# A change to a kernel

A Trainium2 kernel in raw Bass. Each change is traced through the code before it is run; then its result is given, and at the end why.

## The inputs

From the reference program:

~~~python
D_MODEL = 1024
BATCH = 1
SEQ = 256
DEPTH = 2
GRID_W = 64
N_META = 16
HEAD_DIM = 64
N_Q_HEADS = D_MODEL // HEAD_DIM
N_KV_HEADS = 4
GROUP = N_Q_HEADS // N_KV_HEADS
QKV_WIDTH = (N_Q_HEADS + 2 * N_KV_HEADS) * HEAD_DIM
Q_BLOCK = 128
ROPE_AXIS = HEAD_DIM // 2
ROPE_THETA = 10000.0
D_RNN = D_MODEL
N_RG_BLOCKS = 4
RG_BW = D_RNN // N_RG_BLOCKS
CONV_W = 4
CONV_LEFT = 2
RG_C = 8.0
D_FF = 2816
N_ATTN = (DEPTH + 1) // 2
N_REC = DEPTH // 2
NORM_EPS = 1e-6
kernel_name = "hybrid_gqa_rglru_macaron_encoder"
_drawn_inputs = setup_inputs
def setup_inputs(seed: int = 0) -> dict:
    key = jax.random.key(seed)
    ks = jax.random.split(key, 20)
    nrm = lambda k, shape, fan_in: jax.random.normal(k, shape, jnp.float32) * (fan_in ** -0.5)
    a0 = jax.random.uniform(ks[14], (N_REC, 2, D_RNN), jnp.float32, 0.9, 0.999)
    return {
        "x": jax.random.normal(ks[0], (BATCH, SEQ, D_MODEL), jnp.float32),
        "meta_tokens": jax.random.normal(ks[1], (N_META, D_MODEL), jnp.float32),
        "norm_gains": 1.0 + 0.05 * jax.random.normal(ks[2], (DEPTH, 6, D_MODEL), jnp.float32),
        "ffn_w_in": nrm(ks[3], (DEPTH, 2, D_MODEL, 2 * D_FF), D_MODEL),
        "ffn_w_out": nrm(ks[4], (DEPTH, 2, D_FF, D_MODEL), D_FF),
        "attn_w_qkv": nrm(ks[5], (N_ATTN, D_MODEL, QKV_WIDTH), D_MODEL),
        "attn_q_gain": 1.0 + 0.05 * jax.random.normal(ks[6], (N_ATTN, HEAD_DIM), jnp.float32),
        "attn_k_gain": 1.0 + 0.05 * jax.random.normal(ks[7], (N_ATTN, HEAD_DIM), jnp.float32),
        "attn_w_o": nrm(ks[8], (N_ATTN, N_Q_HEADS * HEAD_DIM, D_MODEL), N_Q_HEADS * HEAD_DIM),
        "rec_w_in": nrm(ks[9], (N_REC, D_MODEL, 2 * D_RNN), D_MODEL),
        "rec_conv_w": nrm(ks[10], (N_REC, CONV_W, D_RNN), CONV_W),
        "rec_conv_b": 0.01 * jax.random.normal(ks[11], (N_REC, D_RNN), jnp.float32),
        "rec_gate_w": nrm(ks[12], (N_REC, 2, 2, N_RG_BLOCKS, RG_BW, RG_BW), RG_BW),
        "rec_gate_b": 0.01 * jax.random.normal(ks[13], (N_REC, 2, 2, D_RNN), jnp.float32),
        "rec_lambda": jnp.log(a0) - jnp.log1p(-a0),
        "rec_w_out": nrm(ks[15], (N_REC, D_RNN, D_MODEL), D_RNN),
    }
def setup_inputs(seed=0):
    import zlib
    import numpy as np
    out = dict(_drawn_inputs(seed))
    spreads = {}
    factors = {'rec_conv_b': 4.296, 'rec_gate_b': 34.252}
    for name, (base, spread) in spreads.items():
        noise = np.random.default_rng([zlib.crc32(name.encode()), seed]).standard_normal(out[name].shape)
        drawn = base * np.exp(spread * noise) if base else spread * noise
        out[name] = __import__('jax').numpy.asarray(drawn.astype(out[name].dtype))
    for name, factor in factors.items():
        out[name] = (out[name] * factor).astype(out[name].dtype)
    return out
~~~

## The kernel

This version passes the check below. Parts that the changes do not touch are left out, as marked.

~~~python
from contextlib import ExitStack
import numpy as np
import concourse.bass as bass
from concourse import mybir
ALU = mybir.AluOpType
ACT = mybir.ActivationFunctionType
F32 = mybir.dt.float32
F32R = mybir.dt.float32r
AX_X = mybir.AxisListType.X
P = 128
D = 1024
KC = D // P
SEQ = 256
META = 16
L = SEQ + META
FF = 2816
FC = FF // P
# ... lines 18 to 24 left out
CONVW = 4
CONVL = 2
NB = 4
# ... lines 28 to 31 left out
WEIGHT_SLOTS = 4
UNIT_TILES = 16
# ... lines 34 to 44 left out
U_FFN = [0, U_WO + 4, U_WO + 4 + FFN_UNITS, 0]
U_REC = U_FFN[2] + FFN_UNITS
REC_ORDER = ["x0", "x1", "x2", "x3", "g0", "g1", "e0", "e1", "g2", "g3", "e2", "e3"]
U_ROUT = U_REC + len(REC_ORDER)
U_FFN[3] = U_ROUT + 4
LAST_K = (4, 4, 4, 4, 4, 2)
U_LAST = U_FFN[3] + FFN_IN_UNITS
UNITS = U_LAST + 2 * len(LAST_K)
# ... lines 53 to 58 stand in the diff
VB = 90
C_ID, C_ONES, C_BONES, C_ROT, C_COS, C_SIN = 0, P, P + 1, P + 3, 2 * P + 3, 2 * P + 3 + L
C_N = 2 * P + 3 + 2 * L
NPROJ = 6
# ... lines 63 to 114 left out
def build(nc, x, meta, gains, ffn_in, ffn_out, w_qkv, q_gain, k_gain, w_o, rec_in, conv_w, conv_b,
          gate_w, gate_b, lam, rec_out, consts, out):
    ctx = ExitStack()
    with ctx:
        def sb(name, shape, dt=F32):
            return ctx.enter_context(nc.sbuf_tensor(name, shape, dt))
        def sem(name):
            return ctx.enter_context(nc.semaphore(name))
        h = sb("h", [P, KC, L])
        with nc.sbuf_tensor("rout_x", [P, 2, KC * L], F32) as rout_x:
            pass
        xh, xl = sb("xh", [P, KC, L], F32R), sb("xl", [P, KC, L], F32R)
        raw = sb("raw", [P, WEIGHT_SLOTS, UNIT_TILES * P])
# ... lines 128 to 133 left out
        vec_b = sb("vec_b", [P, VB])
        with nc.sbuf_tensor("split_room", [P, 4, L], F32), nc.sbuf_tensor("split_b", [P, 2, 2, L], F32R) as split_b:
            pass
        tmp = sb("tmp", [P, 8, L])
        pad = sb("pad", [P, 2, L + 4])
        sqb = sb("sqb", [P, 2, L])
        acc = sb("acc", [P, L])
# ... lines 141 to 144 left out
        root = sb("root", [P, L])
# ... lines 146 to 161 left out
        with nc.sbuf_tensor("split_a", [P, 2, 2, L], F32R) as split_a:
            pass
        prow = sb("prow", [P, 4, L])
        with nc.sbuf_tensor("ah", [P, FC, L], F32R) as ah, nc.sbuf_tensor("al", [P, FC, L], F32R) as al:
            pass
        with nc.sbuf_tensor("tok_in", [P, 3, D], F32) as tok_in, nc.sbuf_tensor("vrow", [96, 2, P], F32) as vrow:
            pass
        with nc.sbuf_tensor("qt", [P, QT_N, L], F32) as qt, nc.sbuf_tensor("kd", [P, NKV, L], F32) as kd, \
                nc.sbuf_tensor("vt", [KT, 3, NKV * HD], F32) as vt, nc.sbuf_tensor("pt", [KT, 2, 2, 2, 3, L], F32) as pt:
            pass
        with nc.sbuf_tensor("xc", [P, NB, 2, L], F32) as xc, nc.sbuf_tensor("gr", [P, BLOCKS_HELD, 2, 2, L], F32) as gr, \
                nc.sbuf_tensor("gi", [P, BLOCKS_HELD, 2, 2, L], F32) as gi, nc.sbuf_tensor("gw", [P, BLOCKS_HELD, 2, 2, L], F32) as gw:
# ... lines 174 to 203 left out
                return (a, slice(0, 2 * P)), (a - META, slice(2 * P, L))
            return ((a, slice(0, L)),)
        h_tok, y_tok = (v[:, :, :].rearrange("p c l -> p (c l)")[:, 0:2 * D].rearrange("p (t c) -> p t c", t=2) for v in (mg, tmp))
        last_gain = prow[:, :, :].rearrange("p c l -> p (c l)")[:, 0:D]
        junk = pad[:, :, :].rearrange("p c l -> p (c l)")[:, 0:D // 2]
        gates_used = sem("gates_used")
        xc_rounded, xc_split = sem("conv_rounded"), sem("conv_split")
        s_in, s_vec = sem("gains_landed"), sem("vectors_landed")
        table_loaded, warm_set = sem("table_loaded"), sem("warm_set")
        s_rope = sem("rotary_tables_landed")
        s_xin = sem("tokens_landed")
        quarter_landed = [sem(f"first_unit_quarter{i}_landed") for i in range(2)]
        landed = [sem(f"landed{i}") for i in range(WEIGHT_SLOTS)]
        wh_ready, w_ready, out_unit_used = sem("wh_ready"), sem("w_ready"), sem("out_unit_used")
        vecs_t, x_trans = sem("vecs_transposed"), sem("x_transposed")
        lam_a, lam_v = sem("lambda_act"), sem("lambda_dve")
        h_ready, xh_ready, x_ready = sem("h_ready"), sem("xh_ready"), sem("x_ready")
        hsq_ready, hacc_step, pre_sum, pre_root, rc_ready, r_spread, r_ready = (sem(n) for n in (
            "hsq_ready", "hacc_step", "pre_sum", "pre_root", "rc_ready", "r_spread", "r_ready"))
        gu_done, gate_scaled, silu_done, up_scaled, a_full, ah_ready, a_ready = (sem(n) for n in (
            "gu_done", "gate_scaled", "silu_done", "up_scaled", "a_full", "ah_ready", "a_ready"))
        proj_done, sq_ready, mg_ready, acc_step, post_sum, post_root, h_scaled, hacc_set, root_inverted, h_restored = (sem(n) for n in (
            "proj_done", "sq_ready", "mg_ready", "acc_step", "post_sum", "post_root", "h_scaled", "hacc_set", "root_inverted", "h_restored"))
        qk_done, q_squared, q_gained, q_sum, q_step, q_root, q_rot, q_partner, q_cos, q_sin, q_roped, q_spread, q_final = (sem(n) for n in (
            "qk_done", "q_squared", "q_gained", "q_sum", "q_step", "q_root", "q_rot", "q_partner", "q_cos", "q_sin", "q_roped", "q_spread", "q_final"))
        v_done, rsq_ready, v_ready, k_dup = (sem(n) for n in ("v_done", "rsq_ready", "v_ready", "k_dup"))
        s_done, nmax_ready, p_exp, p_inv, p_norm, t_done, pt_ready, pv_done, oh_ready, o_ready = (sem(n) for n in (
            "s_done", "nmax_ready", "p_exp", "p_inv", "p_norm", "t_done", "pt_ready", "pv_done", "oh_ready", "o_ready"))
        xr_done, pad_zero, xr_scaled, conv_step = (sem(n) for n in ("xr_done", "pad_zero", "xr_scaled", "conv_step"))
        rout_landed = [sem(f"rout_landed{i}") for i in range(4)]
        g_done, sig_done, exp_done, tanh_done, rec_step, root_done, ix_done, b_done, scan_done, ysum_done = (sem(n) for n in (
            "g_done", "sig_done", "exp_done", "tanh_done", "rec_step", "root_done", "ix_done", "b_done", "scan_done", "ysum_done"))
        rout_rounded, rout_split, rout_used, y_rounded, y_split = (sem(n) for n in (
            "rout_rounded", "rout_split", "rout_used", "y_rounded", "y_split"))
        e_done, e_scaled, gelu_done, y_full = (sem(n) for n in ("e_done", "e_scaled", "gelu_done", "y_full"))
        s_out, s_gain = sem("out_stored"), sem("last_gain_landed")
        h_turned, h_turned_copied = sem("h_turned"), sem("h_turned_copied")
        last_unit_used, y_done, y_squared, y_sum, y_root, y_gained = (sem(n) for n in (
            "last_unit_used", "y_done", "y_squared", "y_sum", "y_root", "y_gained"))
        y_factor, out_ready = sem("y_factor"), [sem("out_ready0"), sem("out_ready1")]
        vec_ready = sem("vec_ready")
        mg_rounded, mg_split, first_rounded, first_split = (sem(n) for n in ("first_mg_rounded", "first_mg_split", "first_h_rounded", "first_h_split"))
        norm_q_sum, norm_q_root, norm_q_ready, shift_ready, rest_doubled = (sem(n) for n in (
            "norm_q_sum", "norm_q_root", "norm_q_ready", "shift_ready", "rest_doubled"))
        s_vin, wh_half, w_half = (sem(n) for n in ("norm_gains_landed", "wh_half", "w_half"))
# ... lines 249 to 259 left out
        ROUT_W = (raw[:, ROUT_SLOTS[0], :], raw[:, ROUT_SLOTS[1], :], rout_x[:, 0, 0:UNIT_TILES * P], rout_x[:, 1, 0:UNIT_TILES * P])
        ROUT_BANKS = (2, 3, 4, 5)
        def rout_dst(c):
            o = (L - META) * (c // 4)
            return bank[ROUT_BANKS[c % 4]][:, o:o + L - META]
        FFN_OF_PROJ = {0: 0, 2: 1, 3: 2, 5: 3}
        X_OF_FFN = (0, 2, 3, 5)
# ... lines 267 to 270 left out
        PROJ_T0 = [META if n >= 4 else 0 for n in range(NPROJ)]
        FFN_T0 = [0, 0, 0, META]
        ACC = 9
# ... lines 274 to 280 left out
                     "e0": bank[4:6], "e1": bank[0:2], "e2": bank[4:6], "e3": bank[0:2]}
        GATE_BANKS = (bank[6], bank[7], bank[2], bank[3])
# ... lines 283 to 288 stand in the diff
        def y_parts(n):
            hi, lo = (ah[:, 0:2], ah[:, 2:4]) if n == 0 else (split_a[:, 0], split_a[:, 1])
            return hi[:, :, PROJ_T0[4]:L], lo[:, :, PROJ_T0[4]:L]
        block = ctx.enter_context(nc.Block())
        @block.sync
        def _(sp):
            def load(u, it, kn, src):
                if u >= WEIGHT_SLOTS:
                    sp.wait_ge(w_ready, u - WEIGHT_SLOTS + 1 + WEIGHT_SLOTS * it)
                dst = raw[:, slot(u), 0:kn * 256].rearrange("p (k c) -> p k c", k=kn)
                sp.dma_start(dst, src).then_inc(landed[slot(u)], 16)
            def ffn(n):
                u0 = U_FFN[n]
                vin = ffn_in[n // 2, n % 2].rearrange("(k p) c -> p k c", p=P)
                vout = ffn_out[n // 2, n % 2].rearrange("(k p) c -> p k c", p=P)
                def pair(u, it, col):
# ... lines 305 to 313 stand in the diff
                    pair(u0, 0, 0)
                    pair(u0 + 2, 0, 256)
                if n == 0:
                    vectors()
                with sp.Fori(0, 4) as it:
                    pair(u0 + 4, it, 512 * it + 512)
                    pair(u0 + 6, it, 512 * it + 768)
                pair(u0 + 20, 0, 2560)
# ... lines 322 to 324 left out
                with sp.Fori(0, 4) as it:
                    k0 = 0
                    for j, kn in enumerate(OUT_K):
                        load(u0 + FFN_IN_UNITS + j, it, kn, vout[:, k0:k0 + kn, bass.ds(256 * it, 256)])
                        k0 += kn
            def last_out(vout):
                sp.wait_ge(gu_done, 3 * FC + 1)
                sp.dma_start(last_gain, gains[1, 5:6, :].broadcast_to([P, D])).then_inc(s_gain, 16)
                for half in range(2):
                    for j, kn in enumerate(LAST_K):
                        u = U_LAST + len(LAST_K) * half + j
                        sp.wait_ge(w_ready, u - WEIGHT_SLOTS + 1)
                        dst = raw[:, slot(u), 0:kn * 512].rearrange("p (k c) -> p k c", k=kn)
                        sp.dma_start(dst, vout[:, 4 * j:4 * j + kn, 512 * half:512 * half + 512]).then_inc(landed[slot(u)], 16)
            def vectors():
                sp.dma_start(vrow[V_CONVW:V_CONVB, 1, :], conv_w.rearrange("j (c p) -> (j c) p", p=P)).then_inc(s_vec, 16)
                sp.dma_start(vrow[V_CONVB:V_GATEB, 1, :], conv_b.rearrange("(c p) -> c p", p=P)).then_inc(s_vec, 16)
                sp.dma_start(vrow[V_GATEB:V_LAM, 1, :], gate_b.rearrange("d g (c p) -> (d g c) p", p=P)).then_inc(s_vec, 16)
                sp.dma_start(vrow[V_LAM:V_QG, 1, :], lam.rearrange("d (c p) -> (d c) p", p=P)).then_inc(s_vec, 16)
                for row, gain in ((V_QG, q_gain), (V_KG, k_gain)):
                    sp.dma_start(vrow[row:row + 1, 1, :].rearrange("a (n p) -> a n p", n=2),
                                 gain.rearrange("(a b p) -> a b p", a=1, b=1).broadcast_to([1, 2, HD])).then_inc(s_vec, 16)
                sp.dma_start(cst[:, C_ROT:C_N], consts[:, C_ROT:C_N]).then_inc(s_rope, 16)
            sp.dma_start(tok_in[META:TT, 0, :], x[0:TT - META, :]).then_inc(s_xin, 16)
            sp.dma_start(tok_in[0:TT, 1, :], x[TT - META:2 * TT - META, :]).then_inc(s_xin, 16)
            sp.dma_start(tok_in[0:L - 2 * TT, 2, :], x[2 * TT - META:SEQ, :]).then_inc(s_xin, 16)
# ... lines 351 to 360 left out
            for j, what in enumerate(REC_ORDER):
                n, u = int(what[1]), U_REC + j
                sp.wait_ge(w_ready, u - WEIGHT_SLOTS + 1)
                if what[0] == "g":
                    dst = raw[:, slot(u), :].rearrange("p (g k c) -> p g k c", g=4, k=2)
                    for g in range(4):
                        sp.dma_start(dst[:, g], gate_w[g // 2, g % 2, n].rearrange("(k p) c -> p k c", p=P)).then_inc(landed[slot(u)], 16)
                else:
                    c0 = (D if what[0] == "x" else 0) + 256 * n
                    dst = raw[:, slot(u), :].rearrange("p (k c) -> p k c", k=KC)
                    sp.dma_start(dst, v[:, :, c0:c0 + 256]).then_inc(landed[slot(u)], 16)
            v = rec_out.rearrange("(k p) c -> p k c", p=P)
            vin = ffn_in[1, 1].rearrange("(k p) c -> p k c", p=P)
            def out_weights(j):
                sp.dma_start(ROUT_W[j].rearrange("p (k c) -> p k c", k=2), v[:, 2 * j:2 * j + 2, :]).then_inc(rout_landed[j], 16)
            def next_input(j, col):
                u = U_FFN[3] + j
                sp.dma_start(raw[:, slot(u), :].rearrange("p (k c) -> p k c", k=KC), vin[:, :, col:col + 256]).then_inc(landed[slot(u)], 16)
            sp.wait_ge(g_done, 8 * 3)
            out_weights(0)
            sp.wait_ge(g_done, 8 * 4)
            out_weights(1)
            sp.wait_ge(w_ready, U_REC + REC_ORDER.index("e2") + 1)
            next_input(2, 256)
            sp.wait_ge(w_ready, U_REC + REC_ORDER.index("e3") + 1)
            next_input(3, FF + 256)
            sp.wait_ge(rout_split, 1)
            next_input(0, 0)
            sp.wait_ge(e_done, KC)
            out_weights(2)
            out_weights(3)
            sp.wait_ge(rout_split, 2)
            next_input(1, FF)
            ffn(3)
            for t in range(2):
                for half in range(2):
                    cols = slice(D // 2 * half, D // 2 * (half + 1))
                    sp.wait_ge(out_ready[t], half + 1)
                    sp.dma_start(out[t * P:(t + 1) * P, cols], h_tok[:, t, cols]).then_inc(s_out, 16)
            sp.wait_ge(s_out, 16 * 4)
        @block.tensor
        def _(pe):
# ... lines 403 to 424 left out
            def chunk(tiles, k, norm, t0, done=None):
# ... lines 426 to 430 left out
                if done is not None and k == KC - 1:
                    pe.wait_ge(x_ready, ready)
                    for dst, u, tile in tiles:
                        product(dst, u, tile, xh[:, k, t0:L], xl[:, k, t0:L], False, True).then_inc(done, 1)
# ... lines 435 to 439 left out
                pe.wait_ge(x_ready, ready)
                return [pe.matmul(dst, wh[:, slot(u), tile * P:(tile + 1) * P], xl[:, k, t0:L], start=False, stop=k == KC - 1)
                        for dst, u, tile in tiles]
            def first_tiles(tiles):
                ready = {0: (w_half, 1), 2: (w_half, 2), 4: (w_ready, 1)}
                for half in range(2):
# ... lines 446 to 454 left out
                    for k in ks:
                        pe.wait_ge(x_ready, k + 1)
# ... lines 457 to 476 left out
            def ffn(n):
                u0, f0, x0, t0, pj = U_FFN[n], n * FC, X_OF_FFN[n] * KC, FFN_T0[n], X_OF_FFN[n]
# ... lines 479 to 552 left out
                def group(g, it, banks, check):
                    k0 = 0
# ... lines 555 to 806 left out
            def exact(dst, w, x, first, last):
                n = x.shape[-1] // 2
                for half in range(2):
                    cols = slice(half * n, half * n + n)
                    done = pe.matmul(dst[:, cols], w, x[:, cols], start=first and half == 0, stop=last, skip_group_check=True)
# ... lines 812 to 914 left out
        def _(act):
# ... lines 916 to 920 left out
            def x_high(n, c):
# ... lines 922 to 924 left out
                act.activation(xh[:, c, t0:L], h[:, c, t0:L], ACT.Copy, scale=vec_a[:, g:g + 1]).then_inc(xh_ready, 1)
            def h_square(n, c):
                t0 = PROJ_T0[n - 1] if n else 0
                act.activation(tmp[:, c, t0:L], h[:, c, t0:L], ACT.Square).then_inc(hsq_ready, 1)
            def mg_first(pj):
                t0, g = PROJ_T0[pj], GAIN(*PRE_GAIN[pj + 1], 0)
                act.wait_ge(mg_ready, 8 * pj + 1)
                act.activation(mg_hi[:, t0:L], mg[:, 0, t0:L], ACT.Copy, scale=vec_a[:, g:g + 1]).then_inc(mg_rounded, 1)
            def make_x(n):
                t0, g = PROJ_T0[n - 1], GAIN(*PRE_GAIN[n], 0)
                act.wait_ge(h_scaled, 8 * (n - 1) + 1)
                act.activation(first_hi[:, t0:L], h[:, 0, t0:L], ACT.Copy, scale=vec_a[:, g:g + 1]).then_inc(first_rounded, 1)
# ... lines 937 to 941 left out
            def split_half(u, i):
                act.wait_ge(landed[slot(u)], landed_at[u])
                cols = slice(i * KC * P, (i + 1) * KC * P)
                return act.activation(wh[:, slot(u), cols], raw[:, slot(u), cols], ACT.Copy)
            def root_of_h(n):
                act.wait_ge(pre_sum, n + 1)
                act.activation(rc_pre[:, :], SUM_PRE[0:KT, SC:SC + 3], ACT.Sqrt, bias=0.0 if n else EPS).then_inc(pre_root, 1)
            def square_tile(pj, m, b, it=0):
# ... lines 950 to 953 left out
                act.wait_ge(acc_step, ACC * pj + m + 1 + 2 * it)
                act.activation(sqb[:, m % 2, t0:L], bank[b][:, t0:L], ACT.Square).then_inc(sq_ready, 1)
                if isinstance(it, int):
                    act.activation(mg[:, m, t0:L], bank[b][:, t0:L], ACT.Copy, scale=gains_of[:, g:g + 1]).then_inc(mg_ready, 1)
                else:
                    act.activation(mg[:, bass.ds(2 * it + m, 1), t0:L].rearrange("p a l -> p (a l)"), bank[b][:, t0:L],
                                   ACT.Copy, scale=gains_of[:, bass.ds(2 * it + g, 1)]).then_inc(mg_ready, 1)
            def root_of_projection(pj):
                a = PROJ_T0[pj]
                act.wait_ge(post_sum, pj + 1)
                if pj:
                    act.wait_ge(h_restored, 8 * pj)
                act.activation(root[:, a:L], SUM_POST[:, a:L], ACT.Sqrt, bias=EPS).then_inc(post_root, 1)
                act.wait_ge(post_root, pj + 1)
                act.wait_ge(pre_sum, pj + 1)
                act.activation(hacc[:, a:L], root[:, a:L], ACT.Square, scale=EPS_SCALE).then_inc(hacc_set, 1)
# ... lines 970 to 975 left out
            def lambda_exponents():
                act.wait_ge(vec_ready, 3)
                act.activation(small[:, 0, :], vec_b[:, V_LAM:V_QG], ACT.Abs).then_inc(lam_a, 1)
                act.wait_ge(lam_a, 1)
                act.activation(small[:, 1, :], small[:, 0, :], ACT.Exp, scale=-1.0).then_inc(lam_a, 1)
            def ffn(n, after):
                u0, f0, t0, pj = U_FFN[n], n * FC, FFN_T0[n], X_OF_FFN[n]
# ... lines 983 to 1046 left out
                def next_unit(g, j, it, freed):
                    if g < 3:
                        high(u0 + FFN_IN_UNITS + 4 * g + j + 4, it, OUT_K[j], freed)
                    elif after:
                        high(u0 + FFN_UNITS + j, 0, KC, freed)
# ... lines 1052 to 1059 left out
            def copy_h(i):
                t, half = divmod(i, 2)
                act.wait_ge(h_turned, i + 1)
                act.wait_ge(root_inverted, 5)
                act.activation(h_tok[:, t, 512 * half:512 * half + 512], bank[6][:, :], ACT.Copy, scale=root_tok[:, t:t + 1]).then_inc(h_turned_copied, 1)
            def last_out():
# ... lines 1066 to 1068 left out
                def squares(half, t):
# ... lines 1070 to 1072 left out
                    act.activation(junk, last_bank(half, t)[:, :], ACT.Square, accum_out=ysq[:, t, half:half + 1]).then_inc(y_squared, 1)
# ... lines 1074 to 1078 left out
                for t in range(2):
                    squares(1, t)
                    act.wait_ge(y_sum, t + 1)
                    act.wait_ge(y_squared, 3 + t)
# ... lines 1083 to 1092 stand in the diff
            def attention():
                def squared(t):
                    act.wait_ge(qk_done, t + 1)
# ... lines 1096 to 1098 left out
                    for a, cols in row_parts(t) if t >= KT_N else ((t % 2 * L, slice(0, L)),):
                        last = act.activation(qs_row[:, a:a + cols.stop - cols.start], qk_bank(t)[:, cols], ACT.Square)
# ... lines 1101 to 1106 left out
                    act.activation(qp[:, t % 2, :], qk_bank(t)[:, 0:L], ACT.Copy, scale=qg[:, g:g + 1]).then_inc(q_gained, 1)
                def partners(t):
                    act.wait_ge(q_gained, t + 1)
                    act.wait_ge(q_roped, t - 1)
                    for a in range(0, P, HD):
                        for b, c in ((a, a + HD // 2), (a + HD // 2, a)):
                            last = act.activation(pad[b:b + HD // 2, t % 2, 0:L], qp[c:c + HD // 2, t % 2, :], ACT.Copy)
                    last.then_inc(q_partner, 1)
                def root(t):
# ... lines 1116 to 1121 left out
                    act.activation(v, v, ACT.Sqrt, bias=EPS).then_inc(q_root, 1)
# ... lines 1123 to 1155 left out
                def exponents(s):
# ... lines 1157 to 1159 left out
                    for e, a in enumerate(range(first_tile(s), first_tile(s + 1))):
                        act.activation(prow[:, 2 * (s % 2) + e, :], SCORE[s % 2][:, e, 0:L], ACT.Exp,
                                       scale=hq[:, factor_column(a):factor_column(a) + 1], bias=shift[:, a:a + 1],
# ... lines 1163 to 1187 left out
                        exponents(s + 2)
                high(U_WO + 3, 0)
                load_table(ACT.Sqrt)
# ... lines 1191 to 1196 stand in the diff
                    act.activation(conv_parts(n)[0], xc[:, n], ACT.Copy).then_inc(xc_rounded, 1)
                def gates(n, part=range(8)):
                    if n >= BLOCKS_HELD:
                        act.wait_ge(scan_done, 4 * (n - BLOCKS_HELD) + 4)
                    for o in (8 * n + i for i in part):
# ... lines 1202 to 1205 left out
                        act.activation(dst, GATE_BANKS[o % 4][:, 0:L], ACT.Sigmoid, bias=vec_b[:, v:v + 1]).then_inc(sig_done, 1)
                def tangents(n):
# ... lines 1208 to 1210 left out
                    for d in range(2):
                        for i in range(2):
                            act.activation(gw[:, n % BLOCKS_HELD, d, i, :], gr[:, n % BLOCKS_HELD, d, i, :], ACT.Tanh,
                                           scale=c4[:, d, 2 * n + i:2 * n + i + 1]).then_inc(tanh_done, 1)
                def exponents(n):
                    for d in range(2):
                        for i in range(2):
                            v = gr[:, n % BLOCKS_HELD, d, i, :]
                            act.activation(v, v, ACT.Exp, scale=c8[:, d, 2 * n + i:2 * n + i + 1]).then_inc(exp_done, 1)
# ... lines 1220 to 1224 left out
                def gelu(n):
                    act.wait_ge(e_scaled, 2 * n + 2)
                    v = mg[:, 2 * n:2 * n + 2, PROJ_T0[4]:L]
# ... lines 1228 to 1231 left out
                def y_high(n):
                    act.wait_ge(y_full, n + 1)
                    act.activation(y_parts(n)[0], ys[:, 2 * n:2 * n + 2, PROJ_T0[4]:L], ACT.Copy).then_inc(y_rounded, 1)
                unit_high("x3", None, 1)
                root_of_h(4)
# ... lines 1237 to 1244 stand in the diff
                gates(0, range(4, 8))
                tangents(0)
                gates(1)
# ... lines 1248 to 1279 left out
                high(U_FFN[3] + 1, 0, KC, (rout_used, 2))
            def recurrent_out():
                t0 = PROJ_T0[4]
# ... lines 1283 to 1290 stand in the diff
                split_half(U_FFN[3] + 2, 0)
# ... lines 1292 to 1297 stand in the diff
            def take_h(c):
                act.wait_ge(x_trans, c + 1)
                act.wait_ge(h_ready, c)
                act.activation(h[:, c, :], bank[4 + c % 4][:, 0:L], ACT.Copy).then_inc(h_ready, 1)
            def high_part(u, k0, k1, arrived, done):
# ... lines 1303 to 1315 stand in the diff
            for c in range(5, KC):
                take_h(c)
                x_high(0, c)
            high_part(1, 0, 4, (landed[slot(1)], landed_at[1]), wh_half)
            high_part(1, 4, 8, (landed[slot(1)], landed_at[1]), wh_ready)
# ... lines 1321 to 1342 left out
        def _(dve):
            def low(u, it, kn=KC, units=1):
                dve.wait_ge(wh_ready, u + 1 + WEIGHT_SLOTS * it)
                w = raw[:, slot(u), 0:kn * 256]
                dve.tensor_tensor(wl[:, slot(u), 0:kn * 256], w, wh[:, slot(u), 0:kn * 256].bitcast(F32), ALU.subtract).then_inc(w_ready, units)
            def low_x(n, c):
                t0 = PROJ_T0[n - 1] if n else 0
                g = GAIN(*PRE_GAIN[n], c)
                dve.wait_ge(xh_ready, 8 * n + turn_of(n, c) + 1)
                dve.scalar_tensor_tensor(xl[:, c, t0:L], h[:, c, t0:L], vec_a[:, g:g + 1], xh[:, c, t0:L].bitcast(F32),
                                         ALU.mult, ALU.subtract).then_inc(x_ready, 1)
# ... lines 1354 to 1360 left out
            def add_squares(pj, m, it=0):
                t0 = PROJ_T0[pj]
                dve.wait_ge(sq_ready, 8 * pj + m + 1 + 2 * it)
                dve.wait_ge(acc_step, ACC * pj + m + 2 + 2 * it)
                dve.tensor_tensor(acc[:, t0:L], acc[:, t0:L], sqb[:, m % 2, t0:L], ALU.add).then_inc(acc_step, 1)
            def mg_first(pj):
                t0, g = PROJ_T0[pj], GAIN(*PRE_GAIN[pj + 1], 0)
                dve.wait_ge(mg_rounded, pj + 1)
                dve.scalar_tensor_tensor(mg_lo[:, t0:L], mg[:, 0, t0:L], vec_a[:, g:g + 1], mg_hi[:, t0:L].bitcast(F32),
                                         ALU.mult, ALU.subtract).then_inc(mg_split, 1)
            def clear_sum():
                dve.memset(acc[:, :], 0.0).then_inc(acc_step, 2)
            def invert_root(n):
                dve.wait_ge(hacc_set, n)
                dve.reciprocal(root[:, PROJ_T0[n]:L], root[:, PROJ_T0[n]:L]).then_inc(root_inverted, 1)
            def residual(pj):
                n, t0 = pj + 1, PROJ_T0[pj]
                if pj:
                    dve.wait_ge(h_restored, 8 * pj)
                dve.wait_ge(mg_ready, 8 * pj + 8)
                dve.wait_ge(post_root, pj + 1)
                def scale(c):
                    dve.tensor_tensor(h[:, c, t0:L], h[:, c, t0:L], root[:, t0:L], ALU.mult).then_inc(h_scaled, 1)
                def add(c):
                    dve.wait_ge(h_scaled, 8 * pj + c + 1)
                    dve.tensor_tensor(h[:, c, t0:L], h[:, c, t0:L], mg[:, c, t0:L], ALU.add).then_inc(h_ready, 1)
# ... lines 1387 to 1407 left out
            def sum_squares(n):
                t0 = PROJ_T0[n - 1] if n else 0
                dve.wait_ge(hsq_ready, 8 * n + KC)
                dve.tensor_tensor(tmp[:, 4:8, t0:L], tmp[:, 4:8, t0:L], tmp[:, 0:4, t0:L], ALU.add).then_inc(hacc_step, 1)
                dve.wait_ge(hacc_step, 8 * n + 1)
                dve.tensor_tensor(tmp[:, 4:6, t0:L], tmp[:, 4:6, t0:L], tmp[:, 6:8, t0:L], ALU.add).then_inc(hacc_step, 1)
                dve.wait_ge(hacc_step, 8 * n + 2)
                if n == 0:
                    dve.tensor_tensor(hacc[:, :], tmp[:, 4, :], tmp[:, 5, :], ALU.add).then_inc(hacc_step, KC - 2)
                    return
                dve.wait_ge(hacc_set, n)
                dve.tensor_tensor(tmp[:, 4, t0:L], tmp[:, 4, t0:L], tmp[:, 5, t0:L], ALU.add).then_inc(hacc_step, 1)
                dve.wait_ge(hacc_step, 8 * n + 3)
                dve.tensor_tensor(hacc[:, t0:L], hacc[:, t0:L], tmp[:, 4, t0:L], ALU.add).then_inc(hacc_step, KC - 3)
            def ffn(n, after):
                u0, f0, t0, pj = U_FFN[n], n * FC, FFN_T0[n], X_OF_FFN[n]
# ... lines 1424 to 1428 left out
                if n == 3:
                    dve.reciprocal(root_tok[:, :], SUM_PRE[:, SC + 3:SC + 5]).then_inc(root_inverted, 1)
                if n == 0:
                    dve.wait_ge(vecs_t, 2)
                    dve.tensor_copy(vec_b[:, :], bank[6][:, 0:VB]).then_inc(vec_ready, 1)
# ... lines 1434 to 1488 left out
                def group(g, it=0):
# ... lines 1490 to 1494 left out
                    if g < 3:
                        add_squares(pj, 2 * g, it)
                        add_squares(pj, 2 * g + 1, it)
# ... lines 1498 to 1508 left out
            def last_out():
# ... lines 1510 to 1514 left out
                for i in range(6):
                    low(U_LAST + 4 + i, 0)
                for t in range(2):
                    dve.wait_ge(y_squared, t + 1)
                    dve.tensor_scalar(yrt[:, t, 0:1], ysq[:, t, 0:1], 4.0 / D, 4.0 * EPS, ALU.mult, ALU.add).then_inc(y_sum, 1)
                    gained(0, t)
                low(U_LAST + 10, 0)
                low(U_LAST + 11, 0, 2 * LAST_K[-1])
                dve.wait_ge(h_turned_copied, 4)
                for t in range(2):
# ... lines 1525 to 1528 left out
                    for half in range(2):
                        cols = slice(512 * half, 512 * half + 512)
                        dve.wait_ge(y_gained, 2 + t + 1)
# ... lines 1532 to 1546 stand in the diff
                    dve.wait_ge(q_sum, t + 1)
                    if t < KT_N:
                        dve.tensor_tensor(hs[:, t], QSUM[0:KT, 0:6].rearrange("p (c g) -> p c g", g=2),
# ... lines 1550 to 1565 left out
                def times_sin(t):
# ... lines 1567 to 1571 left out
                    else:
                        dve.wait_ge(q_partner, t - TURNED + 1)
                        rows = pad[:, t % 2, 0:L]
                    dve.tensor_tensor(pad[:, t % 2, 0:L], rows, sin, ALU.mult).then_inc(q_sin, 1)
# ... lines 1576 to 1668 left out
                low(U_WO + 3, 0)
            def recurrent():
                def x_scaled(n):
                    for i in range(2):
                        m = 2 * n + i
                        dve.wait_ge(xr_done, m + 1)
                        if n:
                            dve.wait_ge(conv_step, 2 * CONVW * n)
                        dve.tensor_tensor(pad[:, i, CONVL:CONVL + L], REC_BANKS["x%d" % n][i][:, 0:L], r[:, :], ALU.mult).then_inc(xr_scaled, 1)
                def e_part(n):
                    for i in range(2):
                        m, t = 2 * n + i, slice(PROJ_T0[4], L)
                        dve.wait_ge(e_done, m + 1)
                        dve.tensor_tensor(mg[:, m, t], REC_BANKS["e%d" % n][i][:, t], r[:, t], ALU.mult).then_inc(e_scaled, 1)
                def unit_low(what, units):
# ... lines 1684 to 1690 stand in the diff
                            if tap == 0:
                                dve.tensor_scalar(xc[:, n, i, :], pad[:, i, 0:L], vec_b[:, v:v + 1],
                                                  vec_b[:, V_CONVB + m:V_CONVB + m + 1], ALU.mult, ALU.add).then_inc(conv_step, 1)
                            else:
                                dve.wait_ge(conv_step, 2 * (CONVW * n + tap) + i - 1)
                                dve.scalar_tensor_tensor(xc[:, n, i, :], pad[:, i, tap:tap + L], vec_b[:, v:v + 1], xc[:, n, i, :],
                                                         ALU.mult, ALU.add).then_inc(conv_step, 1)
                def conv_low(n):
                    hi, lo = conv_parts(n)
                    dve.wait_ge(xc_rounded, n + 1)
                    dve.tensor_tensor(lo, xc[:, n], hi.bitcast(F32), ALU.subtract).then_inc(xc_split, 1)
                def held(tile, n, d):
                    return tile[:, n % BLOCKS_HELD, d].rearrange("p m l -> p (m l)")
# ... lines 1704 to 1708 left out
                def scans(n):
                    for d in range(2):
                        dve.wait_ge(exp_done, 4 * n + 2 * d + 2)
                        dve.wait_ge(rec_step, 2 * n + d + 1)
                        dve.scalar_tensor_tensor(held(gi, n, d), held(gr, n, d), 1.0, held(gi, n, d), ALU.add, ALU.mult).then_inc(b_done, 1)
                        dve.wait_ge(b_done, 2 * n + d + 1)
                        for i in range(2):
# ... lines 1716 to 1718 left out
                            dve.tensor_tensor_scan(o_, a_, b_, 0.0, ALU.mult, ALU.add).then_inc(scan_done, 1)
                def gated_input(n):
                    dve.wait_ge(conv_step, 2 * CONVW * (n + 1))
                    for d in range(2):
                        dve.wait_ge(sig_done, 8 * n + 4 * d + 4)
                        v = gi[:, n % BLOCKS_HELD, d]
                        dve.tensor_tensor(v, v, xc[:, n], ALU.mult).then_inc(ix_done, 1)
                def y_sum(n):
                    dve.wait_ge(scan_done, 4 * n + 4)
                    dve.tensor_tensor(ys[:, 2 * n:2 * n + 2, :], gw[:, n % BLOCKS_HELD, 0], gw[:, n % BLOCKS_HELD, 1], ALU.add).then_inc(ysum_done, 1)
                def y_gated(n):
                    dve.wait_ge(gelu_done, n + 1)
                    dve.wait_ge(ysum_done, n + 1)
                    s, t = slice(2 * n, 2 * n + 2), slice(PROJ_T0[4], L)
                    dve.tensor_tensor(ys[:, s, t], ys[:, s, t], mg[:, s, t], ALU.mult).then_inc(y_full, 1)
                def rout_low(j):
                    dve.wait_ge(rout_rounded, j + 1)
                    dve.tensor_tensor(wl[:, ROUT_SLOTS[j], :], ROUT_W[j], wh[:, ROUT_SLOTS[j], :].bitcast(F32), ALU.subtract).then_inc(rout_split, 1)
                def y_low(n):
# ... lines 1738 to 1754 stand in the diff
                conv(2)
                unit_low("e1", 1)
                x_scaled(3)
# ... lines 1758 to 1760 left out
                gated_input(1)
                e_part(0)
                scans(0)
# ... lines 1764 to 1783 stand in the diff
                y_sum(2)
                y_gated(2)
                scans(3)
                y_sum(3)
                y_gated(3)
                low(U_FFN[3], 0, KC, 5)
                low(U_FFN[3] + 1, 0)
# ... lines 1791 to 1797 stand in the diff
                def link(ins):
                    steps[0] += 1
# ... lines 1800 to 1803 left out
                link(dve.tensor_scalar(w, e, 2.0, None, ALU.add))
# ... lines 1805 to 1808 left out
                for k in (13, 11, 9, 7, 5, 3):
                    link(dve.scalar_tensor_tensor(p, p, 1.0 / k, zz, ALU.add, ALU.mult))
                link(dve.scalar_tensor_tensor(p, p, 1.0, z, ALU.add, ALU.mult))
                link(dve.tensor_scalar(m0, vec_b[:, V_LAM:V_QG], -1.0, 0.0, ALU.mult, ALU.max))
                link(dve.scalar_tensor_tensor(m0, p, 2.0, m0, ALU.mult, ALU.add))
                link(dve.tensor_scalar(c4[:, :, :].rearrange("p d c -> p (d c)"), m0, 4.0, None, ALU.mult))
                link(dve.tensor_scalar(c8[:, :, :].rearrange("p d c -> p (d c)"), m0, -8.0, None, ALU.mult))
                link(dve.tensor_scalar(qg[:, 0:1], vec_b[:, V_QG:V_QG + 1], HD ** -0.5, None, ALU.mult))
                link(dve.tensor_copy(qg[:, 1:2], vec_b[:, V_KG:V_KG + 1]))
            dve.memset(warm[:, :], 1.0).then_inc(warm_set, 1)
            dve.memset(acc[:, :], 0.0).then_inc(acc_step, 2)
            dve.memset(pad[:, :, :], 0.0).then_inc(pad_zero, 1)
            def low_part(u, k0, k1, rounded, done):
                dve.wait_ge(*rounded)
                cols = slice(2 * P * k0, 2 * P * k1)
                dve.tensor_tensor(wl[:, slot(u), cols], raw[:, slot(u), cols], wh[:, slot(u), cols].bitcast(F32), ALU.subtract).then_inc(done, 1)
# ... lines 1825 to 1841 stand in the diff
            for c in range(4, KC):
                low_x(0, c)
            low_part(1, 0, 4, (wh_half, 3), w_half)
            low_part(1, 4, 8, (wh_ready, 2), w_ready)
            dve.tensor_scalar(vec_h[:, :], vec_a[:, :], 0.5, None, ALU.mult).then_inc(vec_ready, 1)
            low(2, 0)
            sum_squares(0)
            low(3, 0)
# ... lines 1850 to 1855 left out
            dve.memset(pad[:, :, 0:CONVL], 0.0).then_inc(pad_zero, 1)
            dve.memset(pad[:, :, CONVL + L:], 0.0).then_inc(pad_zero, 1)
# ... lines 1858 to 1861 left out
        def _(pool):
            def restore(n):
                t0 = PROJ_T0[n]
# ... lines 1865 to 1872 stand in the diff
                def times_cos(t):
                    pool.wait_ge(q_gained, t + 1)
# ... lines 1875 to 1877 left out
                def roped(t):
                    pool.wait_ge(q_sin, t + 1)
                    pool.wait_ge(q_cos, t + 1)
                    if t < KT_N:
                        last = pool.tensor_tensor(qn[:, t, :], qc[:, t % 2, :], pad[:, t % 2, 0:L], ALU.add)
                    for a, cols in row_parts(t) if t >= KT_N else ():
                        a += 2 * L * ((t - KT_N) // 2)
                        n = cols.stop - cols.start
                        last = pool.tensor_tensor(qt_row[:, a:a + n], qc[:, t % 2, cols], pad[:, t % 2, cols], ALU.add)
# ... lines 1887 to 1895 left out
                    roped(t)
            rotary()
# ... lines 1898 to 1904 stand in the diff
_OUT = (1, SEQ, D)
def kernel(**inputs):
# ... lines 1907 to 1921 left out
~~~

## The check

Each version is built for the chip and then run in the instruction-level simulator with its race detector on. The run must end, and the outputs must be finite and agree with the reference within bounds. A version can fail by a data race, a semaphore race, a deadlock, NaN or inf, wrong values, a read of memory that it has not written, or a refusal by the build. The simulator fills memory that was never written with NaN and refuses most reads of bytes that still belong to an earlier tile.

## Change 1, to the kernel above

~~~diff
--- before.py
+++ after.py
@@ -53,6 +53,7 @@
 BLOCKS_HELD = 3
 GATES_SPLIT = 2
 ROUT_SPLIT = 2
+TAPPED = 2
 ROUT_PLAN = [(c, 0, 2) for c in range(KC)] + [(c, 2, 4) for c in range(KC)] + [(c, 4, 6) for c in range(6)] + [(c, 6, 8) for c in range(6)] + [(6, 4, 8), (7, 4, 8)]
 GAIN = lambda layer, i, c: (layer * 6 + i) * KC + c
 V_CONVW, V_CONVB, V_GATEB, V_LAM, V_QG, V_KG = 0, 32, 40, 72, 88, 89
@@ -283,6 +284,8 @@
         mg_hi, mg_lo, first_hi, first_lo = split_a[:, 0, 0], split_a[:, 0, 1], split_a[:, 1, 0], split_a[:, 1, 1]
         def turn_of(n, c):
             return (c - 1) % KC if n else c
+        def rout_square(m):
+            return (sqb[:, m % 2] if m % 4 > 1 else pad[:, m % 2, 0:L])[:, PROJ_T0[4]:L]
         def conv_parts(n):
             v = split_a if n == 0 else split_b
             return v[:, 0], v[:, 1]
@@ -305,9 +308,7 @@
                     load(u, it, KC, vin[:, :, bass.ds(col, 256)])
                     load(u + 1, it, KC, vin[:, :, bass.ds(col + FF, 256)])
                 if n == 0:
-                    for k0, k1, done in ((0, 2, quarter_landed[0]), (2, 4, quarter_landed[1]), (4, 8, landed[0])):
-                        sp.dma_start(raw[:, 0, 256 * k0:256 * k1].rearrange("p (k c) -> p k c", k=k1 - k0),
-                                     vin[:, k0:k1, 0:256]).then_inc(done, 16)
+                    sp.dma_start(raw[:, 0, 256 * 4:256 * 8].rearrange("p (k c) -> p k c", k=4), vin[:, 4:8, 0:256]).then_inc(landed[0], 16)
                     load(1, 0, KC, vin[:, :, FF:FF + 256])
                     pair(2, 0, 256)
                 elif n < 3:
@@ -1083,10 +1084,10 @@
                     act.activation(yrt[:, t, 1:2], ysq[:, t, 1:2], ACT.Sqrt, scale=4.0 / D, bias=yrt[:, t, 0:1]).then_inc(y_root, 1)
             def projection(pj, u0):
                 for g in range(4):
-                    if g == 3:
-                        mg_first(pj)
                     square_tile(pj, 2 * g, PROJ_BANKS[pj][g][0])
                     square_tile(pj, 2 * g + 1, PROJ_BANKS[pj][g][1])
+                    if g == 1:
+                        mg_first(pj)
                     if g < 3:
                         high(u0 + g + 4, 0)
                 root_of_projection(pj)
@@ -1191,6 +1192,12 @@
             def recurrent():
                 def unit_high(what, freed, units):
                     high(U_REC + REC_ORDER.index(what), 0, KC, freed, units)
+                def first_tap(n):
+                    act.wait_ge(xr_scaled, 2 * n + 2)
+                    for i in range(2):
+                        m = 2 * n + i
+                        act.activation(xc[:, n, i, :], pad[:, i, 0:L], ACT.Identity, scale=vec_b[:, V_CONVW + m:V_CONVW + m + 1],
+                                       bias=vec_b[:, V_CONVB + m:V_CONVB + m + 1]).then_inc(conv_step, 1)
                 def conv_high(n):
                     act.wait_ge(conv_step, 2 * CONVW * (n + 1))
                     act.wait_ge(hacc_step, 8 * 4 + 8)
@@ -1237,8 +1244,10 @@
                 unit_high("g0", (xr_done, 4), 1)
                 load_table(ACT.Sigmoid)
                 unit_high("g1", (xr_done, 4), 1)
+                first_tap(0)
                 unit_high("e0", (xr_done, 6), 1)
                 conv_high(0)
+                first_tap(1)
                 unit_high("e1", (xr_done, 8), 1)
                 gates(0, range(4))
                 conv_high(1)
@@ -1283,8 +1292,8 @@
                 for m in range(KC):
                     g = GAIN(*POST_GAIN[4], m)
                     act.wait_ge(proj_done, 8 * 4 + m + 1)
-                    act.wait_ge(acc_step, ACC * 4 + m + 1)
-                    act.activation(sqb[:, m % 2, t0:L], rout_dst(m), ACT.Square).then_inc(sq_ready, 1)
+                    act.wait_ge(acc_step, ACC * 4 + max(2, m - 1))
+                    act.activation(rout_square(m), rout_dst(m), ACT.Square).then_inc(sq_ready, 1)
                     act.activation(mg[:, m, t0:L], rout_dst(m), ACT.Copy, scale=vec_a[:, g:g + 1]).then_inc(mg_ready, 1)
                     if m == 0:
                         mg_first(4)
@@ -1292,6 +1301,10 @@
                 root_of_projection(4)
             act.dma_start(tok_in[0:META, 0, :], meta).then_inc(s_xin, 16)
             act.dma_start(cst[:, 0:C_ROT], consts[:, 0:C_ROT]).then_inc(s_in, 16)
+            first_in = ffn_in[0, 0].rearrange("(k p) c -> p k c", p=P)
+            for q in range(2):
+                act.dma_start(raw[:, 0, 512 * q:512 * q + 512].rearrange("p (k c) -> p k c", k=2),
+                              first_in[:, 2 * q:2 * q + 2, 0:256]).then_inc(quarter_landed[q], 16)
             act.dma_start(vrow[:, 0, :], gains.rearrange("l i (c p) -> (l i c) p", p=P)).then_inc(s_vin, 16)
             act.wait_ge(warm_set, 1)
             load_table(ACT.Sqrt)
@@ -1303,13 +1316,13 @@
                 act.wait_ge(*arrived)
                 cols = slice(2 * P * k0, 2 * P * k1)
                 act.activation(wh[:, slot(u), cols], raw[:, slot(u), cols], ACT.Copy).then_inc(done, 1)
+            high_part(0, 0, 2, (quarter_landed[0], 16), wh_half)
+            high_part(0, 2, 4, (quarter_landed[1], 16), wh_half)
             take_h(1)
             act.wait_ge(vec_ready, 1)
             x_high(0, 0)
-            high_part(0, 0, 2, (quarter_landed[0], 16), wh_half)
             x_high(0, 1)
             x_high(0, 2)
-            high_part(0, 2, 4, (quarter_landed[1], 16), wh_half)
             x_high(0, 3)
             x_high(0, 4)
             high_part(0, 4, 8, (landed[0], landed_at[0]), wh_ready)
@@ -1532,15 +1545,17 @@
                         dve.scalar_tensor_tensor(h_tok[:, t, cols], y_tok[:, t, cols], yrt[:, t, 1:2], h_tok[:, t, cols],
                                                  ALU.mult, ALU.add).then_inc(out_ready[t], 1)
             def projection(pj, u0):
-                for g in range(4):
-                    if g == 3:
-                        mg_first(pj)
+                for g in range(3):
                     add_squares(pj, 2 * g)
-                    if g < 3:
-                        add_squares(pj, 2 * g + 1)
+                    add_squares(pj, 2 * g + 1)
+                    if g < 2:
                         low(u0 + g + 4, 0)
                     if g == 0:
                         invert_root(pj)
+                    if g == 1:
+                        mg_first(pj)
+                add_squares(pj, 6)
+                low(u0 + 6, 0)
                 residual(pj)
             def attention():
                 def head_root_in(t):
@@ -1684,7 +1699,7 @@
                     low(U_REC + REC_ORDER.index(what), 0, KC, units)
                 def conv(n):
                     dve.wait_ge(xr_scaled, 2 * n + 2)
-                    for tap in range(CONVW):
+                    for tap in range(1 if n < TAPPED else 0, CONVW):
                         for i in range(2):
                             m = 2 * n + i
                             v = V_CONVW + tap * KC + m
@@ -1738,17 +1753,23 @@
                     hi, lo = y_parts(n)
                     dve.wait_ge(y_rounded, n + 1)
                     dve.tensor_tensor(lo, ys[:, 2 * n:2 * n + 2, PROJ_T0[4]:L], hi.bitcast(F32), ALU.subtract).then_inc(y_split, 1)
+                def restored(chunks):
+                    dve.wait_ge(root_inverted, 4)
+                    dve.wait_ge(x_ready, 8 * 4 + 8)
+                    dve.wait_ge(hsq_ready, 8 * 4 + 8)
+                    for c in chunks:
+                        dve.tensor_tensor(h[:, c, PROJ_T0[4]:L], h[:, c, PROJ_T0[4]:L], root[:, PROJ_T0[4]:L], ALU.mult).then_inc(h_restored, 1)
                 unit_low("x3", 1)
                 rc_of_h(4)
                 invert_root(4)
                 r_of_h(4)
                 x_scaled(0)
+                unit_low("g0", 1)
                 conv(0)
-                unit_low("g0", 1)
                 conv_low(0)
                 x_scaled(1)
+                unit_low("g1", 1)
                 conv(1)
-                unit_low("g1", 1)
                 conv_low(1)
                 unit_low("e0", 1)
                 x_scaled(2)
@@ -1764,20 +1785,24 @@
                 y_sum(0)
                 rooted(1)
                 e_part(1)
+                restored(range(0, 3))
                 unit_low("e2", 3)
                 scans(1)
                 y_sum(1)
                 unit_low("e3", 1)
                 gated_input(2)
                 gated_input(3)
+                restored(range(3, 5))
                 y_gated(0)
                 y_gated(1)
                 e_part(2)
+                restored(range(5, 6))
                 rout_low(0)
                 y_low(0)
                 rout_low(1)
                 y_low(1)
                 e_part(3)
+                restored(range(6, 8))
                 rooted(2)
                 rooted(3)
                 scans(2)
@@ -1791,7 +1816,9 @@
             def recurrent_out():
                 mg_first(4)
                 for m in range(7):
-                    add_squares(4, m)
+                    dve.wait_ge(sq_ready, 8 * 4 + m + 1)
+                    dve.wait_ge(acc_step, ACC * 4 + m + 2)
+                    dve.tensor_tensor(acc[:, PROJ_T0[4]:L], acc[:, PROJ_T0[4]:L], rout_square(m), ALU.add).then_inc(acc_step, 1)
                 residual(4)
             def softplus():
                 steps = [0]
@@ -1825,17 +1852,18 @@
             def copy_h(c):
                 dve.wait_ge(x_trans, c + 1)
                 dve.tensor_copy(h[:, c, :], bank[4 + c % 4][:, 0:L]).then_inc(h_ready, 1)
+            low_part(0, 0, 2, (wh_half, 1), w_half)
             copy_h(0)
             dve.wait_ge(vecs_t, 1)
             dve.tensor_copy(vec_a[:, :], bank[3][:, 0:96]).then_inc(vec_ready, 1)
             dve.wait_ge(h_ready, 2)
-            for c in range(2, 5):
-                copy_h(c)
-            low_part(0, 0, 2, (wh_half, 1), w_half)
+            copy_h(2)
+            copy_h(3)
+            low_part(0, 2, 4, (wh_half, 2), w_half)
+            copy_h(4)
             dve.wait_ge(vec_ready, 1)
             low_x(0, 0)
             low_x(0, 1)
-            low_part(0, 2, 4, (wh_half, 2), w_half)
             low_x(0, 2)
             low_x(0, 3)
             low_part(0, 4, 8, (wh_ready, 1), w_ready)
@@ -1865,8 +1893,6 @@
                 pool.wait_ge(root_inverted, n)
                 pool.wait_ge(x_ready, 8 * n + 8)
                 pool.wait_ge(hsq_ready, 8 * n + 8)
-                if n == 4:
-                    pool.wait_ge(y_full, NB)
                 for c in range(KC):
                     pool.tensor_tensor(h[:, c, t0:L], h[:, c, t0:L], root[:, t0:L], ALU.mult).then_inc(h_restored, 1)
             def rotary():
@@ -1898,7 +1924,6 @@
             restore(1)
             restore(2)
             restore(3)
-            restore(4)
 _INS = ["x", "meta_tokens", "norm_gains", "ffn_w_in", "ffn_w_out", "attn_w_qkv", "attn_q_gain", "attn_k_gain",
         "attn_w_o", "rec_w_in", "rec_conv_w", "rec_conv_b", "rec_gate_w", "rec_gate_b", "rec_lambda", "rec_w_out"]
 _LAYERED = _INS[5:]
~~~

### Trace

1. Hunks in order.
- A constant `TAPPED = 2`, and `rout_square(m)`: `pad[:, m % 2]` for m = 0, 1, 4, 5, `sqb[:, m % 2]` for m = 2, 3, 6, 7.
- The first two quarters of `raw` slot 0 move from the SP queue to the ACT queue, still on `quarter_landed`.
- ACT `projection`: `mg_first` moves from before group 3 to the end of group 1 (`mg_hi`, `mg_rounded`).
- ACT `first_tap(n)` writes `xc[:, n, i, :]` from `pad` and increments `conv_step`. It is called for n = 0 and 1.
- ACT `recurrent_out`: the `acc_step` wait loosens and the destination is `rout_square(m)`.
- ACT start: quarter DMAs added, two `high_part` calls moved earlier.
- DVE `projection`: `mg_first` and `low(u0 + 6)` move.
- DVE `conv`: tap 0 is skipped for n < 2.
- DVE `restored(chunks)` takes over Pool's `restore(4)` (`h`, `root`, `h_restored`). `unit_low("g0")` and `unit_low("g1")` move before the convs.
- DVE `recurrent_out` reads `rout_square(m)`.
- DVE start: `low_part` and `copy_h` reordered.
- Pool: `restore(4)` and its `y_full` wait are removed.

2. Quarter loads. Does anything wait for a queue order that is gone? `high_part(0, 0, 2, (quarter_landed[0], 16), wh_half)` waits on its own semaphore, and `raw` slot 0 has no earlier user. Each semaphore gets one DMA; the full 16 is waited for, which the Trainium skill's DMA page requires. SP still gives `landed[0]` one increment of 16.

3. Start order. DVE now begins with `low_part(0, 0, 2, (wh_half, 1), w_half)`. ACT reaches that increment after `warm_set`, which DVE issues before it, and the quarter. No cycle shows. `h_ready`: `copy_h(0)` gives 1, `take_h(1)` waits 1 and gives 2, DVE waits 2 and continues to 5. `take_h(5)` waits 5. Two engines share this semaphore, but each hand-over is ordered by a wait.

4. ACT and DVE `projection`. ACT squares 0 to 3, then `mg_first`, whose `mg_ready >= 8*pj + 1` is its own earlier increment. DVE adds 0 to 3, runs `low(u0 + 5)`, then waits `mg_rounded`. ACT's square 3 needs `acc_step` 9pj+4, reached by add 1, so it goes on to `mg_first`. `split_a` may share bytes with `prow`; square 3 already waits on a product built from the finished attention output, so the softmax rows should have been consumed, though the PE lines that fix this are left out. `low(u0 + 6)` follows add 6, and ACT's `high(u0 + 6)` precedes squares 6 and 7. Each `low` still occurs once and in unit order.

5. `rout_square`. ACC*4 = 36. `clear_sum` brings the base to 38; add m waits 38+m and raises it to 39+m. ACT m = 0..3 waits 38, m = 4 waits 39 (add 0 complete, same pad half), m = 5 waits 40 (add 1), m = 6 waits 41 (add 2), m = 7 waits 42 (add 3). Each buffer is free when rewritten. Tile 7 remains in `sqb[:, 1]`, the old place, so any final sum over tile 7 finds it. `pad`'s last conv reader, `conv(3)`, precedes the recurrent output by the `conv_step` chain.

6. `restored`. Are Pool's old orders kept? DVE waits `root_inverted` 4, `x_ready` 40, `hsq_ready` 40, as `restore(4)` did. Chunks 0-2, 3-4, 5, 6-7 cover eight, giving `h_restored` 24 + 8 = 32, which `residual(4)` and `root_of_projection(4)` both await at 8*4. Pool's last increments reach 24, awaited by DVE in `residual(3)`, so the two engines' increments are separated. Dropping `y_full` looks like a scheduling choice: no printed reader of `h` lies between the square, the x split and this multiply.

7. `first_tap` operands. Identity with per-partition scale and bias from SBUF is legal on ScalarE. It waits `xr_scaled >= 2n + 2`, so both middle rows are in `pad`. The halo zeros come from DVE memsets; the waits on `pad_zero` are left out, so that order is not settled here.

8. `conv_step` totals. For n = 0: ACT 2, DVE taps 1 to 3 give 6, total 8. `x_scaled(1)` waits 8, so `pad` is not overwritten early. `conv_high(0)` waits 8, and ACT issues `first_tap(0)` before it, so there is no deadlock. `first_tap(1)` waits `xr_scaled` 4, after `x_scaled(1)`. Totals agree.

9. `conv_step` intermediate values. The question is whether each DVE wait still names the increment it needs. The line is `dve.wait_ge(conv_step, 2 * (CONVW * n + tap) + i - 1)`. For n = 0:
- tap 1, i = 0 waits 1. Only ACT's tile 0 can supply it, since no DVE increment precedes it. Good.
- tap 1, i = 1 waits 2. The increments available are ACT tile 0, ACT tile 1, and DVE's own tap 1, i = 0. The value 2 is reached by ACT 0 + ACT 1, or by ACT 0 + DVE tap 1 i = 0.
In the second case DVE reads and rewrites `xc[:, 0, 1, :]` while ACT's `first_tap` may still be writing it.

10. Does another line order ACT's tile 1 before it? `conv` opens with `xr_scaled >= 2n + 2`, DVE's own increments, which only release ACT. `unit_low("g0", 1)` waits `wh_ready` for g0, which ACT raises before `load_table`, g1 and `first_tap(0)`. `conv_low` comes after. Nothing waits for ACT's second activation. When all taps were on DVE, its increments came in one queue's order and 2 meant both tap 0 results; now it does not.

11. Timing. After g0's high part ACT has a table load (about 1.3 µs plus drain), g1's 2048 elements (about 1.7 µs), then the taps; DVE has one 2048-element subtraction (about 2.1 µs). DVE is likely parked at value 1 when tile 0 finishes, so its 272-element tap 1 runs beside ACT's tile 1. The two increments are concurrent.

12. n = 1: `first_tap(1)` gives 9 and 10, DVE waits 9 then 10. The same ambiguity returns. Tap 2, i = 0 waits 3, which can also be ACT 0 with two DVE increments. For n = 2 and 3 all taps are on DVE and the chain is sound.

13. Weighing. The one fault found is in `conv_step`: ACT's second tap-0 increment and DVE's first tap-1 increment are unordered, and either satisfies the wait for 2. It is present on every schedule as an ambiguous wait, while the unordered access to `xc[:, 0, 1, :]` is its consequence; only whether the two overlap in time depends on timing. The ambiguous wait comes before that access, so a semaphore race is the expected first report, with a data race on `xc` as the alternative name. Remaining doubt is in the left-out `pad_zero` waits.

Verdict before the run: it fails with a semaphore race (chance of passing: 6 in 100).

### Result

The version failed with a semaphore race.

~~~text
SemaphoreRace: DVE (I-10817) waits for semaphore $179 conv_step >= 2, which can be met by Activation (I-8692) (incremented it to 2) and also by DVE (I-10815) (incremented it to 3): on hardware the wait may pass after either.
~~~

## Trying a fix

Steps 9 and 10 found it: the wait for 2 is tap 1, i = 1; Activation (I-8692) is tile 1 of `first_tap(0)`, and DVE (I-10815) is tap 1, i = 0. DVE must wait for both activations before its own first increment, in `conv(0)` and likewise `conv(1)`.

~~~diff
--- before.py
+++ after.py
@@ -1700,4 +1700,6 @@
                 def conv(n):
                     dve.wait_ge(xr_scaled, 2 * n + 2)
+                    if n < TAPPED:
+                        dve.wait_ge(conv_step, 2 * CONVW * n + 2)
                     for tap in range(1 if n < TAPPED else 0, CONVW):
                         for i in range(2):
~~~

DVE waits for 2 or 10 before adding to `conv_step`, so only both activations can supply the count, and every later DVE increment is ordered after them. Block totals stay at 8. No cycle shows: `first_tap(n)` needs `x_scaled(n)`, issued earlier, and tap 1 already needed ACT's first tile. Remaining risk is a hidden second fault, likely at the halo zeros or in `restored` and the moved start, whose waits are partly left out. Chance of passing: 83 in 100.

The patched version passed the check.

The run confirms the repair in the simulator; the patched version was not run on a chip. It cures the fault: before any DVE increment of block n, both activations are counted. It orders a little more than the data needs, since DVE's tile 0 tap can no longer overlap ACT's tile 1 activation. Tap 0 stays on ACT. `conv(1)` is mended by the same line. The forecast's doubts rested partly on left-out waits.

## Why change 1 failed

A count must stand for the increment that its reader needs, as the message shows; the Trainium skill's architecture page says that engines run in parallel and meet only through semaphores. In the passing kernel DVE did every tap, so both tap 0 increments preceded any tap 1 increment on one queue.

A chip can be harmed: DVE may read and rewrite `xc` tile 1 while ACT writes it, or before.

The trace in hindsight. Steps 9 and 10 decided it: one found both ways to reach the count, the other found no line that orders ACT's second activation. The totals in step 8 alone would have hidden the fault, since 2 + 6 is 8.

Steps 4 and 7 left doubts on left-out lines: the sharing of `split_a` with `prow`, and the `pad_zero` waits. The patched version keeps those accesses and passed, which settles both for the simulator only. Step 11's timing was an estimate, and the message gives no times. The data race on `xc`, named in step 13 as the alternative report, was not reported for the failing version, and the patched version passed the race detector.

To carry over. When part of a step chain moves to another engine but keeps the chain's semaphore, check at each intermediate wait which engines' increments can make up that number. A correct total at the end shows nothing about the waits inside.
